# Attention block: sign-flipped logits with a min-reduce into the exponential, previous-block mask by affine_select, smaller constants table

A Trainium2 kernel in Tile, reviewed for correctness before it was run.

## The reference

~~~python
import jax, jax.numpy as jnp
from jax import lax
import numpy as np
D_MODEL = 1024
BATCH = 1
SEQ = 1024
DEPTH = 2
N_A_LAYERS = DEPTH // 2
N_B_LAYERS = DEPTH - N_A_LAYERS
CHUNK = 128
A_WIDTH = 2 * D_MODEL
A_GROUPS = 8
A_GROUP_CH = A_WIDTH // A_GROUPS
HEAD_DIM = 64
N_Q_HEADS = D_MODEL // HEAD_DIM
N_KV_HEADS = 4
Q_PER_KV = N_Q_HEADS // N_KV_HEADS
B_WIDTH = N_Q_HEADS * HEAD_DIM
KV_WIDTH = N_KV_HEADS * HEAD_DIM
WINDOW = 128
BLOCK = 128
EPS = 1e-6
kernel_name = "yoco_gmlp_swa_sink_hybrid"
def rms_norm(x, g):
    xf = x.astype(jnp.float32)
    y = xf * lax.rsqrt(jnp.mean(xf * xf, axis=-1, keepdims=True) + EPS)
    return (y * g.astype(jnp.float32)).astype(x.dtype)
def layer_norm(x, g, b):
    xf = x.astype(jnp.float32)
    mu = jnp.mean(xf, axis=-1, keepdims=True)
    var = jnp.mean(jnp.square(xf - mu), axis=-1, keepdims=True)
    y = (xf - mu) * lax.rsqrt(var + EPS)
    return (y * g.astype(jnp.float32) + b.astype(jnp.float32)).astype(x.dtype)
def alibi_slopes(n_heads):
    return jnp.asarray(np.array([2.0 ** (-8.0 * (h + 1) / n_heads) for h in range(n_heads)], dtype=np.float32))
def gmlp_mixer(h, w_in, ln_g, ln_b, w_s, b_s, w_out):
    bsz, s_len, _ = h.shape
    u, v, z = jnp.split(h @ w_in, 3, axis=-1)
    u = jax.nn.gelu(u)
    v = layer_norm(jax.nn.gelu(v), ln_g, ln_b)
    n_chunks = s_len // CHUNK
    v = v.reshape(bsz, n_chunks, CHUNK, A_GROUPS, A_GROUP_CH)
    causal = jnp.tril(jnp.ones((CHUNK, CHUNK), dtype=bool))
    w_causal = jnp.where(causal[None], w_s, 0.0).astype(v.dtype)
    s = jnp.einsum('gts,bnsgc->bntgc', w_causal, v) + b_s.T[:, :, None].astype(v.dtype)
    s = s.reshape(bsz, s_len, A_WIDTH)
    y = u * s * jax.nn.silu(z)
    return y @ w_out
def swa_mixer(h, k, v, w_in, sinks, w_out):
    bsz, s_len, _ = h.shape
    q, z = jnp.split(h @ w_in, 2, axis=-1)
    q = q * (HEAD_DIM ** -0.5)
    n_blocks = s_len // BLOCK
    q_blocks = q.reshape(bsz, n_blocks, BLOCK, N_KV_HEADS, Q_PER_KV, HEAD_DIM).transpose(1, 0, 2, 3, 4, 5)
    pad = jnp.zeros((bsz, BLOCK, N_KV_HEADS, HEAD_DIM), k.dtype)
    k_pad = jnp.concatenate([pad, k], axis=1)
    v_pad = jnp.concatenate([pad, v], axis=1)
    r = jnp.arange(BLOCK)[:, None]
    c = jnp.arange(2 * BLOCK)[None, :]
    dist = BLOCK + r - c
    in_window = (dist >= 0) & (dist < WINDOW)
    slopes = alibi_slopes(N_Q_HEADS).reshape(N_KV_HEADS, Q_PER_KV)
    alibi = -slopes[:, :, None, None] * dist.astype(jnp.float32)
    sink = sinks.astype(jnp.float32).reshape(N_KV_HEADS, Q_PER_KV)[None, :, :, None]
    def block_fn(args):
        i, qb = args
        start = i * BLOCK
        kb = lax.dynamic_slice_in_dim(k_pad, start, 2 * BLOCK, axis=1)
        vb = lax.dynamic_slice_in_dim(v_pad, start, 2 * BLOCK, axis=1)
        logits = jnp.einsum('btkgd,bskd->bkgts', qb, kb).astype(jnp.float32) + alibi
        valid = in_window & ((start - BLOCK + c) >= 0)
        logits = jnp.where(valid, logits, -jnp.inf)
        m = jnp.maximum(jnp.max(logits, axis=-1), sink)
        p = jnp.exp(logits - m[..., None])
        denom = jnp.sum(p, axis=-1) + jnp.exp(sink - m)
        o = jnp.einsum('bkgts,bskd->btkgd', p.astype(vb.dtype), vb).astype(jnp.float32)
        o = o / denom.transpose(0, 3, 1, 2)[..., None]
        return o.astype(h.dtype)
    out = lax.map(block_fn, (jnp.arange(n_blocks), q_blocks))
    out = out.transpose(1, 0, 2, 3, 4, 5).reshape(bsz, s_len, B_WIDTH)
    y = out * jax.nn.silu(z)
    return y @ w_out
def setup_inputs(seed: int = 0) -> dict:
    key = jax.random.key(seed)
    ks = jax.random.split(key, 20)
    f32 = jnp.float32
    nrm = lambda k, shape, scale: jax.random.normal(k, shape, f32) * scale
    x = jax.random.normal(ks[0], (BATCH, SEQ, D_MODEL), f32)
    a_w_in = nrm(ks[1], (N_A_LAYERS, D_MODEL, 3 * A_WIDTH), D_MODEL ** -0.5)
    a_ln_g = 1.0 + nrm(ks[2], (N_A_LAYERS, A_WIDTH), 0.05)
    a_ln_b = nrm(ks[3], (N_A_LAYERS, A_WIDTH), 0.02)
    a_w_s = nrm(ks[4], (N_A_LAYERS, A_GROUPS, CHUNK, CHUNK), CHUNK ** -0.5)
    a_b_s = 1.0 + nrm(ks[5], (N_A_LAYERS, A_GROUPS, CHUNK), 0.1)
    a_w_out = nrm(ks[6], (N_A_LAYERS, A_WIDTH, D_MODEL), A_WIDTH ** -0.5)
    a_pre_g = 1.0 + nrm(ks[7], (N_A_LAYERS, D_MODEL), 0.05)
    a_post_g = 1.0 + nrm(ks[8], (N_A_LAYERS, D_MODEL), 0.05)
    kv_norm_g = 1.0 + nrm(ks[9], (D_MODEL,), 0.05)
    w_k = nrm(ks[10], (D_MODEL, KV_WIDTH), D_MODEL ** -0.5)
    w_v = nrm(ks[11], (D_MODEL, KV_WIDTH), D_MODEL ** -0.5)
    b_w_in = nrm(ks[12], (N_B_LAYERS, D_MODEL, 2 * B_WIDTH), D_MODEL ** -0.5)
    b_sinks = nrm(ks[13], (N_B_LAYERS, N_Q_HEADS), 0.5)
    b_w_out = nrm(ks[14], (N_B_LAYERS, B_WIDTH, D_MODEL), B_WIDTH ** -0.5)
    b_pre_g = 1.0 + nrm(ks[15], (N_B_LAYERS, D_MODEL), 0.05)
    b_post_g = 1.0 + nrm(ks[16], (N_B_LAYERS, D_MODEL), 0.05)
    return {"x": x, "a_w_in": a_w_in, "a_ln_g": a_ln_g, "a_ln_b": a_ln_b, "a_w_s": a_w_s,
            "a_b_s": a_b_s, "a_w_out": a_w_out, "a_pre_g": a_pre_g, "a_post_g": a_post_g,
            "kv_norm_g": kv_norm_g, "w_k": w_k, "w_v": w_v, "b_w_in": b_w_in, "b_sinks": b_sinks,
            "b_w_out": b_w_out, "b_pre_g": b_pre_g, "b_post_g": b_post_g}
def reference(x, a_w_in, a_ln_g, a_ln_b, a_w_s, a_b_s, a_w_out, a_pre_g, a_post_g,
              kv_norm_g, w_k, w_v, b_w_in, b_sinks, b_w_out, b_pre_g, b_post_g):
    bsz, s_len, _ = x.shape
    h = x
    k_shared = None
    v_shared = None
    for layer in range(DEPTH):
        if layer < N_A_LAYERS:
            i = layer
            y = gmlp_mixer(rms_norm(h, a_pre_g[i]), a_w_in[i], a_ln_g[i], a_ln_b[i],
                           a_w_s[i], a_b_s[i], a_w_out[i])
            h = h + rms_norm(y, a_post_g[i])
            if layer == N_A_LAYERS - 1:
                kv_in = rms_norm(h, kv_norm_g)
                k_shared = (kv_in @ w_k).reshape(bsz, s_len, N_KV_HEADS, HEAD_DIM)
                v_shared = (kv_in @ w_v).reshape(bsz, s_len, N_KV_HEADS, HEAD_DIM)
        else:
            j = layer - N_A_LAYERS
            y = swa_mixer(rms_norm(h, b_pre_g[j]), k_shared, v_shared,
                          b_w_in[j], b_sinks[j], b_w_out[j])
            h = h + rms_norm(y, b_post_g[j])
    return h
_drawn_inputs = setup_inputs
def setup_inputs(seed=0):
    import zlib
    import numpy as np
    out = dict(_drawn_inputs(seed))
    spreads = {}
    factors = {'a_ln_b': 5.672}
    for name, (base, spread) in spreads.items():
        noise = np.random.default_rng([zlib.crc32(name.encode()), seed]).standard_normal(out[name].shape)
        drawn = base * np.exp(spread * noise) if base else spread * noise
        out[name] = __import__('jax').numpy.asarray(drawn.astype(out[name].dtype))
    for name, factor in factors.items():
        out[name] = (out[name] * factor).astype(out[name].dtype)
    return out
~~~

## The kernel before

This version passed the check below.

Parts that the change does not touch are left out, as marked.

~~~python
from contextlib import ExitStack
import concourse.bass as bass
import concourse.tile as tile
from concourse import mybir
from concourse._compat import with_exitstack
F32 = mybir.dt.float32
F32R = mybir.dt.float32r
BF16 = mybir.dt.bfloat16
U32 = mybir.dt.uint32
AF = mybir.ActivationFunctionType
ALU = mybir.AluOpType
P = 128
D = 1024
S = 1024
TH = 512
NH = S // TH
KT = D // P
AW = 2048
CT = AW // P
G = 8
NB = S // P
EPS = 1e-6
G_PRE, G_LNG, G_LNB, G_KV, G_BPRE = 0, 8, 24, 40, 48
N_GAIN = 56
C_ID, C_BIAS, C_MERGE, C_PREV, C_QS = 0, 128, 640, 768, 896
N_CONST = 898
def step(*gens):
    for g in gens:
        next(g, None)
def chain(*gens):
    for g in gens:
        yield from g
def drain(g):
    for _ in g:
        pass
@with_exitstack
def tile_yoco(
    ctx: ExitStack,
    tc: tile.TileContext,
    x: bass.AP,
    xT: bass.AP,
    wv_in: bass.AP,
    wuz_in: bass.AP,
    wo_a: bass.AP,
    gains: bass.AP,
    a_post: bass.AP,
    b_post: bass.AP,
    ws_t: bass.AP,
    bs: bass.AP,
    wkv: bass.AP,
    wqz: bass.AP,
    wo_b: bass.AP,
    sinks: bass.AP,
    consts: bass.AP,
    out: bass.AP,
):
    nc = tc.nc
    PS = bass.MemoryType.PSUM
    big = ctx.enter_context(tc.tile_pool(name="big", bufs=1))
    const = ctx.enter_context(tc.tile_pool(name="const", bufs=1))
    wpool = ctx.enter_context(tc.tile_pool(name="wpool", bufs=2))
    st = ctx.enter_context(tc.tile_pool(name="st", bufs=2))
    psum = ctx.enter_context(tc.tile_pool(name="psum", bufs=4, space=PS))
    dram = ctx.enter_context(tc.tile_pool(name="dram", bufs=1, space=bass.MemoryType.DRAM))
    def bank(tag, name):
        return psum.tile([P, 512], F32, tag=tag, name=name)
    h1d = [[dram.tile([P, D], F32, name=f"h1d{h}_{t}") for t in range(4)] for h in range(NH)]
    gn = const.tile([P, N_GAIN], F32, name="gn")
    nc.scalar.dma_start(out=gn, in_=gains)
    ident = const.tile([P, P], F32, name="ident")
    ones = const.tile([P, P], F32, name="ones")
    nc.vector.memset(ones, 1.0)
    small = const.tile([P, 5], F32, name="small")
# ... lines 74 to 76 left out
    def raw_tile(name):
        return wpool.tile([P, 1024], F32, tag="raw", name=f"raw_{name}", bufs=3)
    def wload(src, name):
        raw = raw_tile(name)
        nc.sync.dma_start(out=raw, in_=src)
        return raw
    def split(hi, lo, src):
        nc.scalar.activation(hi, src, AF.Copy)
        nc.vector.tensor_tensor(lo, src, hi.bitcast(F32), ALU.subtract)
    def split_scaled(hi, lo, src, g):
        nc.scalar.activation(hi, src, AF.Copy, scale=g)
        nc.vector.scalar_tensor_tensor(lo, src, g, hi.bitcast(F32), ALU.mult, ALU.subtract)
    class Weights:
        def __init__(self):
            self.order = []
            q, z = ([(wqz[i, m], "q") for m in range(8)] for i in range(2))
            kv = [(wkv[kp], f"kv{kp}") for kp in range(4)]
            self.order += q + kv + z + kv + q + z
            self.order += [(wo_b[gd, cp], "") for gd in range(2) for cp in range(4)]
            self.raw, self.done, self.at = [], [], 0
        def load(self, i):
            while len(self.raw) <= min(i, len(self.order) - 1):
                n = len(self.raw)
                src, kind = self.order[n]
                self.raw.append(wload(src, f"w{n}"))
        def split(self, i):
            while len(self.done) <= min(i, len(self.order) - 1):
# ... lines 104 to 106 left out
                hi = wpool.tile([P, 1024], F32R, tag="whi", name=f"whi{n}")
                lo = wpool.tile([P, 1024], F32R, tag="wlo", name=f"wlo{n}")
                halves = [slice(kk * 512, kk * 512 + 512) for kk in range(2)]
                if kind == "q":
                    rv = raw.rearrange("p (k c) -> p k c", k=KT)
                    g = gn[:, G_BPRE:G_BPRE + KT].unsqueeze(2).broadcast_to([P, KT, P])
                    nc.gpsimd.tensor_tensor(rv, rv, g, ALU.mult)
                if kind[:2] == "kv":
                    for kk, cs in enumerate(halves):
                        split_scaled(hi[:, cs], lo[:, cs], raw[:, cs], gain(G_KV, 2 * int(kind[2:]) + kk))
# ... lines 117 to 137 left out
    def pair(tag, name):
        return (big.tile([P, KT, TH], F32R, tag=tag + "a", name=name + "_hi"),
                big.tile([P, KT, TH], F32R, tag=tag + "b", name=name + "_lo"))
    def rstd(dst, ss, name, n=4):
        nc.vector.tensor_scalar(dst, ss, 1.0 / D, EPS, ALU.mult, ALU.add)
        nc.gpsimd.tensor_tensor(dst, dst, nhalf[:, :n], ALU.pow)
    def sumsq(acc, src, name):
        j = st.tile([P, src.shape[-1]], BF16, tag="junk", name=f"junk_{name}", bufs=1)
        nc.scalar.activation(j, src, AF.Square, accum_out=acc)
    def load_tok(src, name):
        t = st.tile([P, D], F32, tag="xt", name=name)
        nc.sync.dma_start(out=t, in_=src)
        return t
    def xrow(h, t):
        return x[h * TH + t * P:h * TH + (t + 1) * P, :]
    HT = KT // 2
    def add(out, a, b, op, eng=None):
        (eng or nc.vector).tensor_tensor(out, a, b, op)
    def copy(out, a):
# ... lines 157 to 165 left out
    def raw_of(pool, tag, bufs):
        return lambda name: pool.tile([P, 1024], F32, tag=tag, name=f"{tag}_{name}", bufs=bufs)
    def pair_of(pool, t, bufs):
        return lambda name: [pool.tile([P, 1024], F32R, tag=t + e, name=f"{t}{e}_{name}", bufs=bufs)
# ... lines 170 to 174 left out
    def load(t, src):
        nc.sync.dma_start(out=t, in_=src)
        return t
    def sum_tile(name):
        return st.tile([P, 1024], F32, tag="xt", name=name)
    SLOT = {1: "P2a", 2: "P2b", 6: "P0a", 5: "P0b", 7: "P3a", 4: "P3b"}
    T = {}
    def t_alloc(m):
        if m in SLOT:
            t = big.tile([P, 2, HT, TH], F32R, tag=SLOT[m], name=f"T{m}")
            T[m] = (t[:, 0], t[:, 1])
        else:
            T[m] = tuple(big.tile([P, HT, TH], F32R, tag=f"P1_{i}", name=f"T{m}_{i}") for i in range(2))
    rx = [const.tile([P, 4], F32, name=f"rx{h}") for h in range(NH)]
    r1 = [const.tile([P, 4], F32, name=f"r1_{h}") for h in range(NH)]
    mv = const.tile([P, NB, 2], F32, name="mv")
    ve = const.tile([P, NB], F32, name="ve")
    vd = dram.tile([NB, P, AW], F32, name="vd")
    td = {m: dram.tile([8, P, TH], F32, name=f"td{m}") for m in range(1, 8)}
    def x_stats(h, raws):
        ss = const.tile([P, 4], F32, name=f"ssx{h}")
# ... lines 196 to 202 left out
    bc = const.tile([P, NH, TH], F32, tag="gpost", name="bc")
    def broadcast_rstd():
        for h in range(NH):
            dg = sum_tile(f"dg{h}")[:, 0:512].rearrange("p (a b) -> p a b", a=4)
            for j in range(4):
                nc.vector.tensor_scalar(dg[:, j], ident, rx[h][:, j:j + 1], None, ALU.mult)
            ps = bank("s", f"bc{h}")
            nc.tensor.matmul(ps, lhsT=ones, rhs=dg.rearrange("p a b -> p (a b)"), start=True, stop=True)
            copy(bc[:, h], ps)
    uv_ctx = ExitStack()
    uv = uv_ctx.enter_context(tc.tile_pool(name="uv", bufs=1, reuse_waits="tile"))
    def shared(i, shape, dtype, name):
        return uv.tile(shape, dtype, tag=f"shared{i}", name=name)
    def v_layer(ahead):
        vp_ctx = ExitStack()
        vp = vp_ctx.enter_context(tc.tile_pool(name="vp", bufs=1, reuse_waits="tile"))
# ... lines 219 to 221 left out
        xa = big.tile([P, 2, HT, TH], F32, tag="P3b", name="xa")
        xb = big.tile([P, HT, TH], F32, tag="P1_1", name="xb")
        tch = big.tile([P, HT, TH], F32, tag="P1_0", name="tch")
        sch = None
        def xload(dst, l, j, k0, n):
            src = xT[(l * HT + k0) * P:(l * HT + k0 + n) * P, j * TH:(j + 1) * TH]
            nc.sync.dma_start(out=dst[:, k0:k0 + n], in_=src.rearrange("(k p) t -> p k t", p=P))
        def g(l, k):
            return gain(G_PRE, l * HT + k)
        def x22(u, name):
            r = raws.take(name).rearrange("p (k t) -> p k t", k=2)
            src = xT[(HT + 2 * u) * P:(HT + 2 * u + 2) * P, TH:2 * TH]
            nc.sync.dma_start(out=r, in_=src.rearrange("(k p) t -> p k t", p=P))
            return r
        def t_split(m, u, src):
            ks = slice(2 * u, 2 * u + 2)
            split(T[m][0][:, ks], T[m][1][:, ks], src)
        def t_prep(m, u):
# ... lines 240 to 247 left out
            elif m == 5:
                for k in ks:
                    nc.scalar.activation(xa[:, 0, k], xa[:, 0, k], AF.Copy, scale=g(0, k))
                    nc.vector.scalar_tensor_tensor(tch[:, k], xa[:, 1, k], g(0, k), xa[:, 0, k],
                                                   ALU.mult, ALU.subtract)
                t_split(m, u, tch[:, ks[0]:ks[0] + 2])
            elif m == 6:
                r = x22(u, f"x22a{u}")
                for i, k in enumerate(ks):
                    nc.vector.scalar_tensor_tensor(tch[:, k], r[:, i], g(1, k), tch[:, k], ALU.mult, ALU.subtract)
                t_split(m, u, tch[:, ks[0]:ks[0] + 2])
            elif m == 7:
# ... lines 260 to 262 left out
            elif m == 4:
                for k in ks:
                    nc.vector.scalar_tensor_tensor(tch[:, k], xb[:, k], g(1, k), tch[:, k], ALU.mult, ALU.subtract)
                t_split(m, u, tch[:, ks[0]:ks[0] + 2])
            else:
# ... lines 268 to 288 left out
        stats = vp.tile([P, NB, 4, 6], F32, name="bst")
# ... lines 290 to 293 left out
        def done(out, src, i, j, t, Q):
            nc.scalar.activation(out, src, AF.Gelu_apprx_tanh, scale=rx[j][:, t:t + 1])
            emit(out, i, j, t, Q)
        ORDER = (1, 2, 5, 6, 7, 4, 3)
        steps = [(Q, m, u) for Q in range(2) for m in ORDER for u in range(2)]
        ready = {}
        def prep(n):
# ... lines 301 to 304 left out
            if (m, u) == (5, 0):
                sch = big.tile([P, HT, TH], F32, tag="P1_2", name=f"sch{Q}")
# ... lines 307 to 329 left out
        side = chain(x_stats(0, raws), x_stats(1, raws))
        bank_b = bank_c = None
        ahead = iter(ahead)
        a1, e6, e67 = [], None, []
        for n, (Q, m, u) in enumerate(steps):
            if u == 0:
# ... lines 336 to 362 left out
            for t in range(4):
# ... lines 364 to 370 left out
                elif m == 6:
                    if t == 0:
                        e6 = big.tile([P, 4, TH], F32, tag="P1_3", name=f"ve6_{Q}")
# ... lines 374 to 383 left out
                elif m == 3:
                    add(e6[:, t], e6[:, t], ps[t], ALU.add)
                    done(e6[:, t], e6[:, t], 0, 1, t, Q)
            late = {6: (a1, 0), 4: (e67, 1)}.get(m) if Q == 0 else None
            if late:
                for t in range(4):
# ... lines 390 to 394 left out
        for t in range(NB):
            nc.vector.bn_aggr(mv[:, t], stats[:, t].rearrange("p a b -> p (a b)"))
        nc.vector.tensor_scalar(ve, mv[:, :, 1], EPS, None, ALU.add)
        nc.gpsimd.tensor_tensor(ve, ve, nhalf[:, 0:1].broadcast_to([P, NB]), ALU.pow)
        vp_ctx.close()
    def uz_layer():
# ... lines 401 to 425 left out
        def prep2(q):
# ... lines 427 to 432 left out
            s3, s4 = f2[:, 0:512], f2[:, 512:1024]
            add(s1, a21, a22, ALU.add, nc.gpsimd)
            add(s2, s1, a11, ALU.subtract, nc.gpsimd)
            hi, lo = split_piece(pieces, f, f"g2_{q}")
            for i, m in enumerate((6, 5)):
                ops[q][m] = (hi[:, i * 512:(i + 1) * 512], lo[:, i * 512:(i + 1) * 512])
            add(s3, a11, a21, ALU.subtract, nc.gpsimd)
            add(s4, a12, s2, ALU.subtract, nc.gpsimd)
            raws[q] = (f2, a22)
        def prep3(q):
# ... lines 443 to 449 left out
        def product(q, m, ps, first):
            hi, lo = ops[q][m]
            for k in range(HT):
                cs = slice(k * P, (k + 1) * P)
                mm3(ps, hi[:, cs], lo[:, cs], T[m][0][:, k], T[m][1][:, k], first and k == 0, k == HT - 1)
        def scale(s, j):
            add(s, s, bc[:, j], ALU.mult)
        grp = {}
        def group_consts(g):
            d = grp[g] = {}
            d["vg"] = vg = big.tile([P, NB, 256], F32, tag="P1_2", name=f"vg{g}")
            nc.sync.dma_start(out=vg, in_=vd[:, :, g * 256:(g + 1) * 256].rearrange("n p c -> p n c"))
            d["wc"] = wc = up.tile([P, P], F32, tag="wc", name=f"wc{g}", bufs=2)
            nc.sync.dma_start(out=wc, in_=ws_t[:, g])
            bsb = up.tile([P, P], F32, tag="bsb", name=f"bsb{g}", bufs=1)
            nc.sync.dma_start(out=bsb, in_=bs[g * P:(g + 1) * P].partition_broadcast(P))
            nc.gpsimd.affine_select(wc, wc, [[1, P]], ALU.is_ge, 0.0, base=0, channel_multiplier=-1)
            ps = bank("s", f"rb{g}")[:, 0:P]
            nc.tensor.matmul(ps, lhsT=ones, rhs=wc, start=True, stop=True)
            d["t1"] = []
            for i in range(2):
                t1 = up.tile([P, P], F32, tag=f"t1{i}", name=f"t1_{g}{i}", bufs=1)
                nc.vector.scalar_tensor_tensor(t1, ps, gain(G_LNB, 2 * g + i), bsb, ALU.mult, ALU.add)
                d["t1"].append(t1)
        def normalise(g):
            vg = grp[g]["vg"]
            for n in range(NB):
                nc.vector.tensor_scalar(vg[:, n], vg[:, n], mv[:, n, 0:1], ve[:, n:n + 1], ALU.subtract, ALU.mult)
        def spatial(g, i, j):
            d = grp[g]
# ... lines 480 to 484 left out
            nc.vector.scalar_tensor_tensor(psv, psv, gain(G_LNG, 2 * g + i),
                                           d["t1"][i].unsqueeze(1).broadcast_to([P, 4, P]), ALU.mult, ALU.add)
            u = d[0][i, j]
            add(u, u, ps, ALU.mult)
        def finish(g, i, j):
            z = grp[g][1][i, j]
            nc.scalar.activation(z, z, AF.Silu)
            add(z, z, grp[g][0][i, j], ALU.mult)
            m = {(0, 0): 1, (1, 0): 2, (1, 1): 3}.get((i, j))
            if m:
                nc.sync.dma_start(out=td[m][g], in_=z)
        def sums(g):
            z = grp[g][1]
            for m, d, a, b in ((5, (0, 1), (0, 1), (0, 0)), (6, (1, 1), (1, 1), (0, 1)),
                               (7, (0, 0), (1, 1), (0, 0)), (4, (1, 0), (1, 0), (1, 1))):
                add(z[d], z[a], z[b], ALU.subtract, nc.gpsimd)
                nc.sync.dma_start(out=td[m][g], in_=z[d])
        def second(q, c):
            a = bank("s", f"ua{q}")
            product(q, 2, a, True)
            add(c[0, 0], c[0, 0], a, ALU.add)
            scale(c[0, 0], 0)
        fetch(0)
        yield
# ... lines 509 to 513 left out
        up = up_ctx.enter_context(tc.tile_pool(name="up", bufs=1, reuse_waits="tile"))
        more = up.tile([P, 6, TH], F32, name="uz_slots")
        four = big.tile([P, 4, TH], F32, tag="P1_3", name="uz_slots4")
        slots += [more[:, i] for i in range(6)] + [four[:, i] for i in range(4)]
        group_consts(0)
        fetch(1)
        prev = None
        for q in range(len(quads) + 1):
            live = q < len(quads)
# ... lines 523 to 530 left out
            if q > 0:
                pg, pz, pb, pcc, pc = prev
                product(q - 1, 4, pb, False)
                pc[1, 0] = slot()
                add(pc[1, 0], pb, bc[:, 0], ALU.mult)
                if pz:
                    finish(pg, 1, 0)
# ... lines 538 to 541 left out
            if q > 0:
                product(q - 1, 3, pcc, False)
                add(pc[0, 1], pc[0, 1], pcc, ALU.add)
                scale(pc[0, 1], 1)
                if pz:
                    finish(pg, 0, 1)
                    sums(pg)
                    del grp[pg]
                else:
                    for i in range(2):
                        for j in range(2):
                            nc.scalar.activation(pc[i, j], pc[i, j], AF.Gelu_apprx_tanh)
                del ops[q - 1]
            if not live:
# ... lines 556 to 577 left out
            add(c[1, 1], c[1, 1], cc, ALU.add)
            scale(c[1, 1], 1)
            if zz:
                finish(g, 1, 1)
# ... lines 582 to 588 left out
    def post_gain(src, name):
        g = const.tile([P, D], F32, tag="gpost", name=name)
        nc.sync.dma_start(out=g, in_=src.partition_broadcast(P))
        return g
    def yo_alloc(tags, name):
        t = [big.tile([P, 2, D], F32, tag=f"P1_{i}", name=f"{name}_{i}") for i in tags]
        return [t[i // 2][:, i % 2] for i in range(4)]
    def load_tok(src, name):
        t = st.tile([P, D], F32, tag="xt", name=name)
        nc.sync.dma_start(out=t, in_=src)
        return t
    def evac_out(yo, ss, ps, t, gd, gp, name):
        cs = slice(gd * 512, gd * 512 + 512)
        sumsq(ss[:, gd, t:t + 1], ps, f"{name}_{gd}_{t}")
        nc.vector.tensor_tensor(yo[:, cs], ps, gp[:, cs], ALU.mult)
    def chain_a(h, yo, ss, xs=None):
        r = const.tile([P, 4], F32, tag="rpa", name=f"rpa{h}")
        nc.vector.tensor_tensor(r, ss[:, 0], ss[:, 1], ALU.add)
        rstd(r, r, f"pa{h}")
        s1 = const.tile([P, 4], F32, tag="s1", name=f"s1_{h}")
        for t in range(4):
            xt = xs[t] if xs else load_tok(xrow(h, t), f"xa{h}_{t}")
            nc.vector.scalar_tensor_tensor(yo[t], yo[t], r[:, t:t + 1], xt, ALU.mult, ALU.add)
            nc.sync.dma_start(out=h1d[h][t], in_=yo[t])
            sumsq(s1[:, t:t + 1], yo[t], f"h1{h}_{t}")
            yield
        rstd(r1[h], s1, f"h1{h}")
        yield
    def norm_h1(h, n, yo=None):
        for t in range(4):
            if yo is None:
                xt = load_tok(h1d[h][t], f"hb{h}_{t}")
                src = xt
            else:
                xt = st.tile([P, D], F32, tag="xt", name=f"hb{h}_{t}")
                src = yo[t]
            nc.vector.tensor_scalar(xt, src, r1[h][:, t:t + 1], None, ALU.mult)
            yield
            for kq in range(2):
                ps = bank("s", f"nt{h}_{t}_{kq}").rearrange("p (k t) -> p k t", k=4)
                for k in range(4):
                    c = (kq * 4 + k) * P
                    nc.tensor.transpose(ps[:, k], xt[:, c:c + P], ident)
                sl = (slice(None), slice(kq * 4, kq * 4 + 4), slice(t * P, (t + 1) * P))
                split(n[0][sl], n[1][sl], ps)
            yield
    def out_layer():
        op_ctx = ExitStack()
        op = op_ctx.enter_context(tc.tile_pool(name="op", bufs=1, reuse_waits="tile"))
        gp = post_gain(a_post, "gpa")
        sch = op.tile([P, 8, TH], F32, name="scho")
        hl = [big.tile([P, 4, 1024], F32R, tag=t, name=f"ohilo{t}") for t in ("P0a", "P0b")]
        more = [big.tile([P, 4, 1024], F32, tag=t, name=f"oraw{t}") for t in ("P2a", "P2b")]
# ... lines 642 to 658 left out
        def s_prep(m, u):
# ... lines 660 to 663 left out
            if m == 6:
                add(s, s, r, ALU.subtract, nc.gpsimd)
            elif m == 7:
                d = tmps.take(f"o{m}{u}")
                add(d, r, s, ALU.subtract, nc.gpsimd)
                s = d
            elif m == 5:
# ... lines 671 to 677 left out
            if m == 2:
                a22 = s_raws.take(f"o1_{u}")
                fetch(a22, u, 1, 1)
                add(s_view(u), s_view(u), a22, ALU.add, nc.gpsimd)
            return split_piece(s_pieces, s, f"s{m}{u}")
        steps = [(m, u) for m in (1, 2, 6, 7, 4, 5, 3) for u in range(4)]
        ready = {}
        def prep(n):
            if n < len(steps):
                ready[n] = (t_prep(*steps[n]), s_prep(*steps[n]))
        yo = [None, None]
        ss = [const.tile([P, 2, 4], F32, name=f"ssa{h}") for h in range(2)]
        side = iter(())
        half = [slice(0, 512), slice(512, 1024)]
        def done(t, i, j, dst):
            sumsq(ss[j][:, i, t:t + 1], dst, f"oa{i}{j}_{t}")
            add(dst, dst, gp[:, half[i]], ALU.mult)
        prep(0)
        prep(1)
        for u in range(4):
            fetch(s_view(u), u, 1, 0)
        for n, (m, u) in enumerate(steps):
            if (m, u) == (4, 0):
                xs = [load(op.tile([P, D], F32, tag="xo", name=f"xo{t}", bufs=2) if t > 1 else
                           st.tile([P, D], F32, tag="xt", name=f"xo{t}"), xrow(0, t)) for t in range(4)]
# ... lines 703 to 734 left out
                    copy(yo[1][t][:, half[1]], ps[t])
                elif m == 4:
                    evac_out(yo[0][t], ss[0], ps[t], t, 1, gp, "oa10")
                elif m == 5:
                    dst = yo[1][t][:, half[1]]
                    add(dst, dst, ps[t], ALU.add)
                    done(t, 1, 1, dst)
                else:
                    dst = yo[1][t][:, half[0]]
                    add(dst, dst, ps[t], ALU.add)
                    done(t, 0, 1, dst)
            if m == 4:
                n0 = pair("P3", "n0")
                side = chain(chain_a(0, yo[0], ss[0], xs), iter(range(2)), norm_h1(0, n0, yo[0]))
        drain(side)
        op_ctx.close()
        return n0, yo[1], ss[1]
    warm = bank("s", "warm")
    for _ in range(8):
        nc.tensor.matmul(warm[:, 0:P], lhsT=ones, rhs=ones, start=True, stop=True)
    nc.scalar.dma_start(out=ident, in_=consts[:, C_ID:C_ID + P])
    uz = uz_layer()
    v_layer(uz)
    drain(uz)
    uv_ctx.close()
    n0, yo, ss = out_layer()
    bp = ctx.enter_context(tc.tile_pool(name="bp", bufs=1))
    bias = bp.tile([P, 4, P], F32, name="bias")
    nc.sync.dma_start(out=bias.rearrange("p a b -> p (a b)"), in_=consts[:, C_BIAS:C_BIAS + 512])
    mrg = bp.tile([P, P], F32, name="mrg")
    nc.sync.dma_start(out=mrg, in_=consts[:, C_MERGE:C_MERGE + P])
    mprev = bp.tile([P, P], F32, name="mprev")
    nc.sync.dma_start(out=mprev, in_=consts[:, C_PREV:C_PREV + P])
    neg = bp.tile([P, P], F32, name="neg")
    nc.vector.memset(neg, -1e30)
    kh = [bp.tile([P, 2, S], F32R, name=f"kh{i}") for i in range(2)]
    kl = bp.tile([P, 2, S], F32R, name="kl")
    qsc = bp.tile([P, 2], F32, name="qsc")
    nc.sync.dma_start(out=qsc, in_=consts[:, C_QS:C_QS + 2])
    snk = bp.tile([P, 4, 4], F32, name="snk")
    nc.sync.dma_start(out=snk.rearrange("p a b -> p (a b)"), in_=sinks.partition_broadcast(P))
    half = [slice(0, 64), slice(64, P)]
    vt = big.tile([P, NB, 256], F32, tag="P1_1", name="vt")
    def qz_tile(h, which, m, n):
        hi, lo = wnext()
        ps = bank("mm", f"qz{h}_{which}_{m}")
        for k in range(KT):
            cs = slice(k * P, (k + 1) * P)
            mm3(ps, hi[:, cs], lo[:, cs], n[0][:, k], n[1][:, k], k == 0, k == KT - 1)
            if k % 2 == 1 and k < KT - 1:
                yield
        return ps
    def q_phase(h, n, q):
        for m in range(8):
            ps = yield from qz_tile(h, 0, m, n)
            for par in range(2):
                rw, ot = half[par], half[1 - par]
                g = qsc[rw, m // 4:m // 4 + 1]
                nc.scalar.activation(q[par][rw, m], ps[rw], AF.Copy, scale=g)
                nc.vector.scalar_tensor_tensor(q[par][ot, m], ps[rw], g, q[par][rw, m].bitcast(F32),
                                               ALU.mult, ALU.subtract)
            yield
    def z_phase(h, n, z, m0, m1):
        for m in range(m0, m1):
            ps = yield from qz_tile(h, 1, m, n)
            zt = z[m // 4]
            nc.scalar.activation(zt[:, m % 4], ps, AF.Copy)
            if m % 2 == 1:
                zs = zt[:, m % 4 - 1:m % 4 + 1]
                nc.scalar.activation(zs, zs, AF.Silu)
            yield
    def kv_phase(h, n):
        pk = [bank("mm", f"pk{h}_{i}") for i in range(2)]
# ... lines 808 to 825 left out
        for i in range(2):
            for par in range(2):
                rw, ot = half[par], half[1 - par]
                nc.scalar.activation(kh[par][rw, i, hs], pk[i][rw], AF.Copy)
                nc.scalar.activation(kh[par][ot, i, hs], pk[i][rw], AF.Copy)
                nc.vector.tensor_tensor(kl[rw, i, hs], pk[i][rw], kh[par][rw, i, hs].bitcast(F32), ALU.subtract)
            nc.vector.tensor_copy(vt[:, h * 4 + 2 * i:h * 4 + 2 * i + 2].rearrange("p a b -> p (a b)"), pv[i])
    class Unit:
        def __init__(self, b, p, gp, q, z):
            self.b, self.p, self.gp, self.q, self.z = b, p, gp, q, z
            self.id = f"{b}_{p}_{gp}"
        def scores(self):
            b, p, gp, q = self.b, self.p, self.gp, self.q
            bs_ = slice((b % 4) * P, (b % 4 + 1) * P)
            w0 = 0 if b > 0 else P
            pr = bp.tile([P, 4, P + 1], F32, tag="pr", name=f"pr{self.id}", bufs=2)
            mx = bp.tile([P, 2, 2], F32, tag="mx", name=f"mx{self.id}", bufs=2)
            nc.vector.tensor_copy(pr[:, :, P].rearrange("p (a b) -> p a b", a=2),
                                  snk[:, 2 * p:2 * p + 2, 2 * gp:2 * gp + 2])
            pss = []
            for par in range(2):
                pss.append(bank("s", f"s{self.id}_{par}").rearrange("p (g s) -> p g s", g=2))
            ks = slice(b * P - P + w0, (b + 1) * P)
            for g in range(2):
                m = p * 4 + gp * 2 + g
                for par in range(2):
                    nc.tensor.matmul(pss[par][:, g, w0:256], lhsT=q[par][:, m, bs_], rhs=kh[par][:, p, ks],
                                     start=g == 0, stop=False, skip_group_check=True)
            for g in range(2):
                m = p * 4 + gp * 2 + g
                for par in range(2):
                    rw = half[par]
                    nc.tensor.matmul(pss[par][:, g, w0:256], lhsT=q[par][rw, m, bs_], rhs=kl[rw, p, ks],
                                     start=False, stop=g == 1, skip_group_check=True)
            for par in range(2):
                ps = pss[par]
                c = ps[:, :, P:256]
                nc.vector.copy_predicated(c, mrg.bitcast(U32).unsqueeze(1).broadcast_to([P, 2, P]),
                                          ps[:, :, 0:P] if b > 0 else neg.unsqueeze(1).broadcast_to([P, 2, P]))
                kv = 2 * p + par
                for g in range(2):
                    gg = 2 * gp + g
                    nc.vector.tensor_tensor_reduce(pr[:, 2 * par + g, 0:P], c[:, g], bias[:, gg], 4.0 ** -kv,
                                                   snk[:, kv, gg:gg + 1], ALU.add, ALU.max, mx[:, par, g:g + 1])
            nm = bp.tile([P, 2, 2], F32, tag="nm", name=f"nm{self.id}", bufs=2)
            dn = bp.tile([P, 2, 2], F32, tag="dn", name=f"dn{self.id}", bufs=2)
            nc.vector.tensor_scalar(nm, mx, -1.0, None, ALU.mult)
            for i in range(4):
                nc.scalar.activation(pr[:, i], pr[:, i], AF.Exp, bias=nm[:, i // 2, i % 2:i % 2 + 1],
                                     accum_out=dn[:, i // 2, i % 2:i % 2 + 1])
            self.pr, self.dn = pr, dn
        def normalise(self):
            dn, pv = self.dn, self.pr[:, :, 0:P]
            nc.vector.reciprocal(dn, dn)
            nc.vector.tensor_tensor(pv, pv, dn.rearrange("p a b -> p (a b)").unsqueeze(2).broadcast_to([P, 4, P]),
                                    ALU.mult)
        def transposes(self):
            pt = bank("s", f"pt{self.id}")
            for i in range(4):
                nc.tensor.transpose(pt[:, i * P:(i + 1) * P], self.pr[:, i, 0:P], ident)
            ptv = pt.rearrange("p (a b) -> p a b", a=4)
            self.pc = pc = bp.tile([P, 4, P], F32, tag="pc", name=f"pc{self.id}")
            nc.scalar.activation(pc, ptv, AF.Copy)
            nc.gpsimd.affine_select(pc, pc, [[0, 4], [1, P]], ALU.is_ge, 0.0, base=0, channel_multiplier=-1)
            if self.b > 0:
                self.pp = bp.tile([P, 4, P], F32, tag="pp", name=f"pp{self.id}")
                nc.vector.tensor_tensor(self.pp, ptv, mprev.unsqueeze(1).broadcast_to([P, 4, P]), ALU.mult)
        def values(self):
            b, p, gp, q, z = self.b, self.p, self.gp, self.q, self.z
            bs_ = slice((b % 4) * P, (b % 4 + 1) * P)
            o = bank("s", f"o{self.id}")
            for par in range(2):
                kv = 2 * p + par
                rw = slice(par * 64, par * 64 + 64)
                gs = slice(2 * par, 2 * par + 2)
                vs = slice(kv * 64, kv * 64 + 64)
                nc.tensor.matmul(o[rw, 0:256], lhsT=vt[:, b, vs],
                                 rhs=self.pc[:, gs].rearrange("p a b -> p (a b)"), start=True, stop=b == 0)
                if b > 0:
                    nc.tensor.matmul(o[rw, 0:256], lhsT=vt[:, b - 1, vs],
                                     rhs=self.pp[:, gs].rearrange("p a b -> p (a b)"), start=False, stop=True)
            ms = slice(p * 4 + gp * 2, p * 4 + gp * 2 + 2)
            yt = bp.tile([P, 2, P], F32, tag="pp", name=f"yt{self.id}")
            nc.vector.tensor_tensor(yt, o[:, 0:256].rearrange("p (a b) -> p a b", a=2),
                                    z[p][:, gp * 2:gp * 2 + 2, bs_], ALU.mult)
            split(q[0][:, ms, bs_], q[1][:, ms, bs_], yt)
    def attn(h, q, z, fill, total, late=0):
        taken = [0, 0]
        n = 30 if late else 36
        def more():
            taken[0] += 1
            while taken[1] < min(total, total * taken[0] / n) + late * max(0, taken[0] - n):
                taken[1] += 1
                step(fill)
        units = [Unit(b, p, gp, q, z) for p in range(2) for gp in range(2) for b in range(4 * h, 4 * h + 4)]
        for i in range(len(units) + 2):
            if i < len(units):
                units[i].scores()
# ... lines 924 to 931 left out
    def out_b0(y, yo, gp):
        ss = const.tile([P, 2, 4], F32, tag="ss", name="ssb0")
# ... lines 934 to 949 left out
    def final(h, t, yo, ss):
        er = const.tile([P, 2], F32, tag="ef", name=f"ef{h}_{t}", bufs=2)
        e, r = er[:, 0:1], er[:, 1:2]
        nc.vector.tensor_scalar(e, ss[:, 0, t:t + 1], 1.0 / D, EPS, ALU.mult, ALU.add)
        nc.vector.tensor_scalar(r, ss[:, 1, t:t + 1], 1.0 / D, e, ALU.mult, ALU.add)
        nc.gpsimd.tensor_tensor(r, r, nhalf[:, 0:1], ALU.pow)
        xt = load_tok(h1d[h][t], f"hf{h}_{t}")
        for i in range(2):
            cs = slice(i * 512, i * 512 + 512)
            nc.vector.scalar_tensor_tensor(yo[:, cs], yo[:, cs], r, xt[:, cs], ALU.mult, ALU.add)
            if (h, t) == (1, 3) or i == 1:
                cs = cs if (h, t) == (1, 3) else slice(0, D)
                nc.sync.dma_start(out=out[h * TH + t * P:h * TH + (t + 1) * P, cs], in_=yo[:, cs])
    def out_b1(y, yo, gp, ss0, yo0):
        ss = const.tile([P, 2, 4], F32, tag="ss", name="ssb1")
# ... lines 965 to 993 left out
    z0, z1 = ([big.tile([P, 4, TH], F32, tag=f"P1_{2 * i}", name=f"z{h}_{i}") for i in range(2)]
# ... lines 995 to 1005 left out
        ss = yield from out_b0(q0, yo, gp)
        yield from out_b1(q1, yo_alloc((1, 2), "yb1"), gp, ss, yo)
    fill = chain(z_phase(1, n1, z1, 2, 8), tail())
    attn(1, q1, z1, fill, 56, 2)
    drain(fill)
def _layouts(i):
    import numpy as np
    def c(a):
        return np.ascontiguousarray(a)
    f = np.float32
    w = i["a_w_in"][0]
    v = w[:, 2048:4096].reshape(4, 2, P, 4, 512).transpose(3, 0, 2, 1, 4).reshape(4, 4, P, 1024)
    uz = np.stack([w[:, 0:2048], w[:, 4096:6144]])
    uz = uz.reshape(2, 8, P, 16, P).transpose(0, 3, 2, 1, 4).reshape(2, 16, P, 1024)
    wo = i["a_w_out"][0].reshape(8, 2, P, 2, 512).transpose(3, 0, 2, 1, 4).reshape(2, 8, P, 1024)
    gains = np.concatenate([a.reshape(-1, P) for a in (
        i["a_pre_g"][0], i["a_ln_g"][0], i["a_ln_b"][0], i["kv_norm_g"], i["b_pre_g"][0])]).T
    wst = i["a_w_s"][0].transpose(2, 0, 1)
    kv = np.concatenate([i["w_k"], i["w_v"]], axis=1)
    kv = kv.reshape(4, 2, P, 512).transpose(0, 2, 1, 3).reshape(4, P, 1024)
    qz = i["b_w_in"][0].reshape(8, P, 2, 2, 2, 4, 64).transpose(2, 3, 5, 1, 0, 4, 6).reshape(2, 8, P, 1024)
    wob = i["b_w_out"][0].reshape(2, 2, 4, 64, D).transpose(0, 2, 1, 3, 4)
    wob = wob.reshape(4, 2, P, 2, 512).transpose(3, 0, 2, 1, 4).reshape(2, 4, P, 1024)
    r = np.arange(P)[:, None]
    j = np.arange(P)[None, :]
    dist = np.where(j <= r, r - j, r - j + P).astype(f)
    slopes = np.array([2.0 ** (-8.0 * (h + 1) / 16) for h in range(4)], f)
    cst = np.zeros((P, N_CONST), f)
    cst[:, C_ID:C_ID + P] = np.eye(P, dtype=f)
    cst[:, C_BIAS:C_BIAS + 512] = (-slopes[None, :, None] * dist[:, None, :]).reshape(P, 512)
    cst[:, C_MERGE:C_MERGE + P] = (j > r).astype(f)
    cst[:, C_PREV:C_PREV + P] = (r > j).astype(f)
    for p in range(2):
        cst[0:64, C_QS + p] = 0.125 * 4.0 ** (2 * p)
        cst[64:P, C_QS + p] = 0.125 * 4.0 ** (2 * p + 1)
    return {
        "x": c(i["x"][0]), "xT": c(i["x"][0].T), "wv_in": c(v), "wuz_in": c(uz), "wo_a": c(wo),
        "gains": c(gains), "a_post": c(i["a_post_g"][0]), "b_post": c(i["b_post_g"][0]),
        "ws_t": c(wst), "bs": c(i["a_b_s"][0].reshape(-1)), "wkv": c(kv), "wqz": c(qz), "wo_b": c(wob),
        "sinks": c(i["b_sinks"][0]), "consts": cst,
    }
def kernel(**inputs):
    import numpy as _np
    import concourse.bacc as _bacc
    import concourse.tile as _tile
    from concourse import mybir as _mybir
    from concourse.bass_utils import run_bass_kernel_spmd as _run
    nc = _bacc.Bacc("TRN2", target_bir_lowering=False, num_devices=1)
    arrays, args = {}, []
    for name, a in _layouts({k: _np.asarray(v) for k, v in inputs.items()}).items():
        arrays[f"in_{name}_dram"] = a
        args.append(nc.dram_tensor(f"in_{name}_dram", a.shape, _mybir.dt.from_np(a.dtype), kind="ExternalInput").ap())
    args.append(nc.dram_tensor("out_0_dram", (S, D), F32, kind="ExternalOutput").ap())
    with _tile.TileContext(nc) as tc:
        tile_yoco(tc, *args)
    r = _run(nc, [arrays], core_ids=[0])
    return _np.ascontiguousarray(r.results[0]["out_0_dram"])[None]
~~~

## The change

The attention units now keep logits negated: the fused reduce scales by `-(4.0 ** -kv)` and takes a min against a negated sink, so its result is already the bias that the exponential needs, and `scale=-1.0` restores the sign. This removes the `nm` tile and one vector instruction per unit. The previous-block probabilities are masked on GpSimd from the SBUF copy `pc` instead of by a vector multiply out of PSUM. The mask table `mprev` and its columns in `consts` are therefore dropped.

~~~diff
--- before.py
+++ after.py
@@ -21,10 +21,10 @@
 NB = S // P
 EPS = 1e-6
 G_PRE, G_LNG, G_LNB, G_KV, G_BPRE = 0, 8, 24, 40, 48
 N_GAIN = 56
-C_ID, C_BIAS, C_MERGE, C_PREV, C_QS = 0, 128, 640, 768, 896
-N_CONST = 898
+C_ID, C_BIAS, C_MERGE, C_QS = 0, 128, 640, 768
+N_CONST = 770
 def step(*gens):
     for g in gens:
         next(g, None)
 def chain(*gens):
@@ -762,18 +762,17 @@
     bias = bp.tile([P, 4, P], F32, name="bias")
     nc.sync.dma_start(out=bias.rearrange("p a b -> p (a b)"), in_=consts[:, C_BIAS:C_BIAS + 512])
     mrg = bp.tile([P, P], F32, name="mrg")
     nc.sync.dma_start(out=mrg, in_=consts[:, C_MERGE:C_MERGE + P])
-    mprev = bp.tile([P, P], F32, name="mprev")
-    nc.sync.dma_start(out=mprev, in_=consts[:, C_PREV:C_PREV + P])
     neg = bp.tile([P, P], F32, name="neg")
     nc.vector.memset(neg, -1e30)
     kh = [bp.tile([P, 2, S], F32R, name=f"kh{i}") for i in range(2)]
     kl = bp.tile([P, 2, S], F32R, name="kl")
     qsc = bp.tile([P, 2], F32, name="qsc")
     nc.sync.dma_start(out=qsc, in_=consts[:, C_QS:C_QS + 2])
     snk = bp.tile([P, 4, 4], F32, name="snk")
     nc.sync.dma_start(out=snk.rearrange("p a b -> p (a b)"), in_=sinks.partition_broadcast(P))
+    nc.vector.tensor_scalar(snk, snk, -1.0, None, ALU.mult)
     half = [slice(0, 64), slice(64, P)]
     vt = big.tile([P, NB, 256], F32, tag="P1_1", name="vt")
     def qz_tile(h, which, m, n):
         hi, lo = wnext()
@@ -864,15 +863,13 @@
                                           ps[:, :, 0:P] if b > 0 else neg.unsqueeze(1).broadcast_to([P, 2, P]))
                 kv = 2 * p + par
                 for g in range(2):
                     gg = 2 * gp + g
-                    nc.vector.tensor_tensor_reduce(pr[:, 2 * par + g, 0:P], c[:, g], bias[:, gg], 4.0 ** -kv,
-                                                   snk[:, kv, gg:gg + 1], ALU.add, ALU.max, mx[:, par, g:g + 1])
-            nm = bp.tile([P, 2, 2], F32, tag="nm", name=f"nm{self.id}", bufs=2)
+                    nc.vector.tensor_tensor_reduce(pr[:, 2 * par + g, 0:P], c[:, g], bias[:, gg], -(4.0 ** -kv),
+                                                   snk[:, kv, gg:gg + 1], ALU.add, ALU.min, mx[:, par, g:g + 1])
             dn = bp.tile([P, 2, 2], F32, tag="dn", name=f"dn{self.id}", bufs=2)
-            nc.vector.tensor_scalar(nm, mx, -1.0, None, ALU.mult)
             for i in range(4):
-                nc.scalar.activation(pr[:, i], pr[:, i], AF.Exp, bias=nm[:, i // 2, i % 2:i % 2 + 1],
+                nc.scalar.activation(pr[:, i], pr[:, i], AF.Exp, bias=mx[:, i // 2, i % 2:i % 2 + 1], scale=-1.0,
                                      accum_out=dn[:, i // 2, i % 2:i % 2 + 1])
             self.pr, self.dn = pr, dn
         def normalise(self):
             dn, pv = self.dn, self.pr[:, :, 0:P]
@@ -885,12 +882,12 @@
                 nc.tensor.transpose(pt[:, i * P:(i + 1) * P], self.pr[:, i, 0:P], ident)
             ptv = pt.rearrange("p (a b) -> p a b", a=4)
             self.pc = pc = bp.tile([P, 4, P], F32, tag="pc", name=f"pc{self.id}")
             nc.scalar.activation(pc, ptv, AF.Copy)
-            nc.gpsimd.affine_select(pc, pc, [[0, 4], [1, P]], ALU.is_ge, 0.0, base=0, channel_multiplier=-1)
             if self.b > 0:
                 self.pp = bp.tile([P, 4, P], F32, tag="pp", name=f"pp{self.id}")
-                nc.vector.tensor_tensor(self.pp, ptv, mprev.unsqueeze(1).broadcast_to([P, 4, P]), ALU.mult)
+                nc.gpsimd.affine_select(self.pp, pc, [[0, 4], [-1, P]], ALU.is_ge, 0.0, base=-1, channel_multiplier=1)
+            nc.gpsimd.affine_select(pc, pc, [[0, 4], [1, P]], ALU.is_ge, 0.0, base=0, channel_multiplier=-1)
         def values(self):
             b, p, gp, q, z = self.b, self.p, self.gp, self.q, self.z
             bs_ = slice((b % 4) * P, (b % 4 + 1) * P)
             o = bank("s", f"o{self.id}")
@@ -1033,9 +1030,8 @@
     cst = np.zeros((P, N_CONST), f)
     cst[:, C_ID:C_ID + P] = np.eye(P, dtype=f)
     cst[:, C_BIAS:C_BIAS + 512] = (-slopes[None, :, None] * dist[:, None, :]).reshape(P, 512)
     cst[:, C_MERGE:C_MERGE + P] = (j > r).astype(f)
-    cst[:, C_PREV:C_PREV + P] = (r > j).astype(f)
     for p in range(2):
         cst[0:64, C_QS + p] = 0.125 * 4.0 ** (2 * p)
         cst[64:P, C_QS + p] = 0.125 * 4.0 ** (2 * p + 1)
     return {
~~~

## The check

The check is the build for the chip, then a run in the instruction-level simulator with its race detector on. The run must end, and the outputs must be finite and agree with the reference within bounds. The ways it can end:

A. it passes
B. a data race: two accesses to the same memory (SBUF, PSUM or DRAM) that nothing orders, a PSUM bank conflict among them
C. a semaphore race: a wait that different increments can meet, or an increment or clear that is not ordered with a wait and can change what the wait sees
D. deadlock or hang: instructions wait on each other for ever, whether the build finds the cycle, the simulator stops, or the run times out
E. NaN or inf turns up in an output or on the way
F. wrong values: finite, but they differ from the reference by more than the check allows
G. a read of memory that was never written or still holds another tile's data, or an access out of bounds
H. the build refuses the kernel: no space, an operand or instruction that the hardware rules do not allow, or a check of the builder such as low-precision accumulation
I. the chip stops the program with an error

## The review, before the run

**Sign algebra.** `snk` is loaded by DMA and then negated once in place; Tile orders the two through the tile. The reduce now writes `pr = -(c + bias) * 4^-kv`, which is −logit. With `ALU.min` and the initial value −sink it gives `mx = min(-logit, -sink) = -m`. The activation computes `exp(-1 * pr + mx) = exp(logit - m)`. Column `P` of `pr` is copied from the negated `snk`, so it becomes `exp(sink - m)` and still enters `accum_out`. Every use of `snk` shown (the copy and the reduce's start value) wants the negated form.

**Does the accumulator see the scaled value?** If it ignored the scale, a min over unscaled logits would be useless. The earlier version settles this. For kv = 3 the unscaled maximum is 64 times a logit of about 2.5, near 150. `exp(2.5 - 150)` underflows in fp32, so the denominators would have been zero. That version passed, so the reduction runs on the scaled output. A moderate error in `m` would cancel in the normalisation anyway.

**Masked entries in block 0.** `neg` is −1e30, so `pr` becomes about +1e30·4^-kv. The min ignores it, and the exponential of a huge negative number is 0. No infinity appears, because 1e30 is well inside fp32.

**`mx` lifetime.** It is now read by ScalarE rather than by the `nm` instruction. It has `bufs=2`, and the reduce two units later waits for the four `Exp` instructions. `nm` had the same wait before, so there is no new cycle.

**Masks.** `pc` has the key on partition p and the query on free index j. The new select keeps `-1 + p - j >= 0`, that is p > j, exactly the old `(r > j)` table. The pattern `[[0, 4], [-1, P]]` matches the `[P, 4, P]` tile. The current-block select still keeps j ≥ p.

**Order on `pc`.** ScalarE writes the raw copy, the `pp` select reads it, and the in-place select on `pc` follows in the code. Reversing the last two would zero the wanted entries. They are in the right order, and Tile records the write-after-read. Each partition is read and written by the same GpSimd core, so the lack of a barrier between the cores does not matter. Both operands are in SBUF, so GpSimd does not touch PSUM.

**Tag `pp`, one slot, shared with `yt`.** The first write of `pp` moves from VectorE to GpSimd; the sequence of tiles in the tag is unchanged. `pp` waits for the readers of the preceding tile in the slot. The `pc` select now waits behind `pp`, but the readers that free the slot do not depend on this unit's `pc`. Cross-engine release waits come from Tile. For b = 0 no `pp` is made, and `values` skips it with `if b > 0`.

**PSUM.** `pt` is now read by ScalarE alone, so it is freed sooner and one reader of the bank disappears. The score and output banks are unchanged.

**Constants.** Identity is 0–127, bias 128–639, merge 640–767, `C_QS` 768–769, and `N_CONST = 770`. The host writes the same columns that the kernel loads. No shown line still uses `mprev`, `C_PREV` or `nm`.

**Numerics.** Multiplying by −1 is exact, and ScalarE applies the affine step as one fused multiply-add, so the exponent argument is as before. The select replaces a multiply by 0 or 1. SBUF use falls.

**Least trusted place.** `ALU.min` as the second op of `tensor_tensor_reduce`, with a negative scale, is a new form of an instruction seen only with max. Negative `base` and step in `affine_select` come next, followed by the hidden lines of `attn`.

Chances: A 93%, B 1%, C 0.5%, D 1%, E 1%, F 1.5%, G 0.5%, H 1%, I 0.5%.
Forecast: A

## The result

The version passed the check.

## An earlier try

An earlier version of this change failed with a data race:

~~~text
PsumBankConflict: PSUM bank conflict (core 0): PE WRITE(o1_0_0_5881) and the earlier PE WRITE(o1_0_0_5881) both use PSUM bank 1, partitions 0-31, and nothing orders them: the earlier instruction is PE instruction #3402 and engine PE is only synchronized with PE instructions through #3366. PSUM collision: two Tensor Engine matmuls from different row tiles (stationary operands at SBUF partitions 0 and 64, tiling mode 64x64) write the same PSUM bank quadrant (partitions 0-63 and 0-63) without ordering. The PE array runs different row tiles of one tiling mode concurrently; on trn2 this is NRT error 1004 (PSUM_COLLISION) at 4 or more fp32 columns per matmul and silently wrong sums at 1-2 columns. Order the two with a semaphore wait, or put them on different banks. (neuron-cc's scheduler fences such pairs, in a pass concourse does not run; Tile serializes the accesses to each PSUM bank.)
Prior Instruction I-5884 :  PE Matmult out=[dt.float32@o1_0_0_5881_set:[[512, 64], [128, 2], [1, 64]]] in=[dt.float32@pm1_0_0_5817_set:[[256, 64], [1, 128]], dt.float32@vt_4973_set:[[2048, 64], [1, 64]]] start_tensor_calc=False stop_tensor_calc=False tile_size=(64, 64) tile_position=(0, 0) 
[cut]
~~~

From that version to this one:

~~~diff
--- before.py
+++ after.py
@@ -757,33 +757,29 @@
     v_layer(uz)
     drain(uz)
     uv_ctx.close()
     n0, yo, ss = out_layer()
     bp = ctx.enter_context(tc.tile_pool(name="bp", bufs=1))
     bias = bp.tile([P, 4, P], F32, name="bias")
     nc.sync.dma_start(out=bias.rearrange("p a b -> p (a b)"), in_=consts[:, C_BIAS:C_BIAS + 512])
     mrg = bp.tile([P, P], F32, name="mrg")
     nc.sync.dma_start(out=mrg, in_=consts[:, C_MERGE:C_MERGE + P])
-    neg = bp.tile([P, 1], F32, name="neg")
+    neg = bp.tile([P, P], F32, name="neg")
     nc.vector.memset(neg, -1e30)
     kh = [bp.tile([P, 2, S], F32R, name=f"kh{i}") for i in range(2)]
     kl = bp.tile([P, 2, S], F32R, name="kl")
     qsc = bp.tile([P, 2], F32, name="qsc")
     nc.sync.dma_start(out=qsc, in_=consts[:, C_QS:C_QS + 2])
     snk = bp.tile([P, 4, 4], F32, name="snk")
     nc.sync.dma_start(out=snk.rearrange("p a b -> p (a b)"), in_=sinks.partition_broadcast(P))
     nc.vector.tensor_scalar(snk, snk, -1.0, None, ALU.mult)
     half = [slice(0, 64), slice(64, P)]
     vt = big.tile([P, NB, 256], F32, tag="P1_1", name="vt")
-    vt8 = bp.tile([P, 256], F32, name="vt8")
-    nc.vector.memset(vt[half[1], 0], 0.0)
-    def vrows(sh, i, cs):
-        return vt[half[sh], i, cs] if i < NB else vt8[half[sh], cs]
     def qz_tile(h, which, m, n):
         hi, lo = wnext()
         ps = bank("mm", f"qz{h}_{which}_{m}")
         for k in range(KT):
             cs = slice(k * P, (k + 1) * P)
             mm3(ps, hi[:, cs], lo[:, cs], n[0][:, k], n[1][:, k], k == 0, k == KT - 1)
             if k % 2 == 1 and k < KT - 1:
                 yield
         return ps
@@ -826,27 +822,19 @@
                         hi[:, vs], lo[:, vs], k == 0 and t4 % 2 == 0, k == KT - 1 and t4 % 2 == 1)
                 yield
         hs = slice(h * TH, (h + 1) * TH)
         for i in range(2):
             for par in range(2):
                 rw, ot = half[par], half[1 - par]
                 nc.scalar.activation(kh[par][rw, i, hs], pk[i][rw], AF.Copy)
                 nc.scalar.activation(kh[par][ot, i, hs], pk[i][rw], AF.Copy)
                 nc.vector.tensor_tensor(kl[rw, i, hs], pk[i][rw], kh[par][rw, i, hs].bitcast(F32), ALU.subtract)
-            b = h * 4 + 2 * i
-            pvv = pv[i].rearrange("p (a b) -> p a b", a=2)
-            lo, up = half
-            nc.scalar.activation(vt[lo, b:b + 2], pvv[lo], AF.Copy)
-            if b + 2 < NB:
-                nc.vector.tensor_copy(vt[up, b + 1:b + 3], pvv[up])
-            else:
-                nc.vector.tensor_copy(vt[up, b + 1], pvv[up, 0])
-                nc.vector.tensor_copy(vt8[up], pvv[up, 1])
+            nc.vector.tensor_copy(vt[:, h * 4 + 2 * i:h * 4 + 2 * i + 2].rearrange("p a b -> p (a b)"), pv[i])
     class Unit:
         def __init__(self, b, p, gp, q, z):
             self.b, self.p, self.gp, self.q, self.z = b, p, gp, q, z
             self.id = f"{b}_{p}_{gp}"
         def scores(self):
             b, p, gp, q = self.b, self.p, self.gp, self.q
             bs_ = slice((b % 4) * P, (b % 4 + 1) * P)
             w0 = 0 if b > 0 else P
             pr = bp.tile([P, 4, P + 1], F32, tag="pr", name=f"pr{self.id}", bufs=2)
@@ -889,46 +877,38 @@
             nc.vector.tensor_tensor(pv, pv, dn.rearrange("p a b -> p (a b)").unsqueeze(2).broadcast_to([P, 4, P]),
                                     ALU.mult)
         def transposes(self):
             pt = bank("s", f"pt{self.id}")
             for i in range(4):
                 nc.tensor.transpose(pt[:, i * P:(i + 1) * P], self.pr[:, i, 0:P], ident)
             ptv = pt.rearrange("p (a b) -> p a b", a=4)
             self.pc = pc = bp.tile([P, 4, P], F32, tag="pc", name=f"pc{self.id}")
             nc.scalar.activation(pc, ptv, AF.Copy)
-            self.pm = pm = bp.tile([P, 4, 64], F32, tag="pm", name=f"pm{self.id}")
-            for sh in range(2):
-                rw = half[sh]
-                d = pc[rw, :, rw]
-                sg = 1 - 2 * sh
-                if sh or self.b > 0:
-                    nc.gpsimd.affine_select(pm[rw], d, [[0, 4], [-sg, 64]], ALU.is_gt if sh == 0 else ALU.is_ge,
-                                            0.0, base=0, channel_multiplier=sg)
-                nc.gpsimd.affine_select(d, d, [[0, 4], [sg, 64]], ALU.is_ge if sh == 0 else ALU.is_gt,
-                                        0.0, base=0, channel_multiplier=-sg)
+            if self.b > 0:
+                self.pp = bp.tile([P, 4, P], F32, tag="pp", name=f"pp{self.id}")
+                nc.gpsimd.affine_select(self.pp, pc, [[0, 4], [-1, P]], ALU.is_ge, 0.0, base=-1, channel_multiplier=1)
+            nc.gpsimd.affine_select(pc, pc, [[0, 4], [1, P]], ALU.is_ge, 0.0, base=0, channel_multiplier=-1)
         def values(self):
             b, p, gp, q, z = self.b, self.p, self.gp, self.q, self.z
             bs_ = slice((b % 4) * P, (b % 4 + 1) * P)
             o = bank("s", f"o{self.id}")
-            cols = [slice((2 * p + par) * 64, (2 * p + par) * 64 + 64) for par in range(2)]
-            gs = [slice(2 * par, 2 * par + 2) for par in range(2)]
             for par in range(2):
-                nc.tensor.matmul(o[half[par], 0:256], lhsT=vt[:, b, cols[par]],
-                                 rhs=self.pc[:, gs[par]].rearrange("p a b -> p (a b)"),
-                                 start=True, stop=False, skip_group_check=True)
-            for par in range(2):
-                for sh in range(0 if b > 0 else 1, 2):
-                    ov = o[half[par], 0:256].rearrange("p (a b) -> p a b", a=2)
-                    nc.tensor.matmul(ov[:, :, half[sh]], lhsT=vrows(sh, b + 2 * sh - 1, cols[par]),
-                                     rhs=self.pm[half[sh], gs[par]],
-                                     start=False, stop=sh == 1, skip_group_check=True)
+                kv = 2 * p + par
+                rw = slice(par * 64, par * 64 + 64)
+                gs = slice(2 * par, 2 * par + 2)
+                vs = slice(kv * 64, kv * 64 + 64)
+                nc.tensor.matmul(o[rw, 0:256], lhsT=vt[:, b, vs],
+                                 rhs=self.pc[:, gs].rearrange("p a b -> p (a b)"), start=True, stop=b == 0)
+                if b > 0:
+                    nc.tensor.matmul(o[rw, 0:256], lhsT=vt[:, b - 1, vs],
+                                     rhs=self.pp[:, gs].rearrange("p a b -> p (a b)"), start=False, stop=True)
             ms = slice(p * 4 + gp * 2, p * 4 + gp * 2 + 2)
-            yt = bp.tile([P, 2, P], F32, tag="yt", name=f"yt{self.id}")
+            yt = bp.tile([P, 2, P], F32, tag="pp", name=f"yt{self.id}")
             nc.vector.tensor_tensor(yt, o[:, 0:256].rearrange("p (a b) -> p a b", a=2),
                                     z[p][:, gp * 2:gp * 2 + 2, bs_], ALU.mult)
             split(q[0][:, ms, bs_], q[1][:, ms, bs_], yt)
     def attn(h, q, z, fill, total, late=0):
         taken = [0, 0]
         n = 30 if late else 36
         def more():
             taken[0] += 1
             while taken[1] < min(total, total * taken[0] / n) + late * max(0, taken[0] - n):
~~~

## Which parts matter

Each of these was run through the same check:

- the change without its part at lines 25 to 26 (from `C_ID, C_BIAS, C_MERGE, C_PREV, C_QS = 0, 128, 640, 768, 896`) of the kernel before: passed the check
- the change without its part at lines 868 to 874 (from `nc.vector.tensor_tensor_reduce(pr[:, 2 * par + g, 0:P], c[:, g], bias[`) of the kernel before: gave wrong values ("output 0 (1, 1024, 1024): relative error 7.521e-02 (under 2e-2 is asked for); farthest at (0, 0, 484): 2.2262110710144043 for 3.5399010181427")

## Why

**Three edits tied by one sign.** `snk` is negated once, right after its DMA (`nc.vector.tensor_scalar(snk, snk, -1.0, None, ALU.mult)`). The reduce uses `-(4.0 ** -kv)` with `ALU.min`, so `pr` holds −logit and `mx` holds −m. The exponential takes `bias=mx[...]` and `scale=-1.0`, giving exp(logit − m). Column `P` of `pr` comes from the negated `snk` and becomes exp(sink − m).

A run decides that the negated `snk` needs the other two; no run separates the reduce from the exponential. Without the part that starts at the reduce, `snk` stays negated while the logits stay positive, so the denominators hold exp(−sink − m), with m taken against −sink. That run gave finite wrong values, relative error 7.521e-02 against 2e-2.

**Large numbers.** In block 0, `neg` is −1e30. Scaling by −1/64 for kv = 3 leaves about +1.6e28, which the min ignores and which `scale=-1.0` turns into an exponential of 0. No infinity arises.

**Masks.** `pc` has the key on partition p and the query on j. The new select keeps p − j − 1 ≥ 0, the old `(r > j)` table. With `base=0` each diagonal entry would also weight a value row of block b − 1: finite wrong values (not run).

**Order on `pc`.** The `pp` select reads the raw copy and stands before the in-place select on `pc`; Tile keeps that write after the read. If the two were swapped, one would keep j ≥ p and the other p > j, so `pp` would be all zero (not run). Both run on GpSimd on equal partitions. The Trainium skill, "GPSIMD Engine Reference", warns of stale reads only where another core wrote the partitions.

**Slots.** `pp` and `yt` share one slot in unchanged code order. In `transposes` the in-place select on `pc` now stands behind the `pp` select in the GpSimd queue. The `pp` select may wait for the slot's previous holder, whose readers come from an earlier unit. No cycle was found. `mx` has `bufs=2` and is held until the four `Exp` have read it.

**Output bank.** The earlier try failed here. It split the correction product into 64-row operands, `vrows(sh, ...)` against `self.pm[half[sh], ...]`, both row halves writing `o[half[par]]`. Disjoint columns did not help: the tool names stationary operands at SBUF partitions 0 and 64 whose matmuls write one bank quadrant, with nothing to order them. The tile's name, `o1_0_0`, puts it at b = 1, and the loop `range(0 if b > 0 else 1, 2)` first produces both halves there.

The version that passed uses `vt[:, b, vs]` and `vt[:, b - 1, vs]`, all 128 partitions, so both products into one half of `o` come from the same row tile. The two `par` halves write different quadrants, so the `start=True` of the second leaves the first's sum alone. In `scores` the 64-row products do use different row tiles, but each `par` has its own bank `pss[par]`.

**Constants.** Kernel and host share `C_QS` and `N_CONST`. The run that kept the old offsets passed, so the compaction is neutral.

**Not settled.** The earlier try already had the negated form but stopped on the conflict, so it says nothing of the numbers. No run isolates the new select, and the error of the passing run is not shown.

## On a chip

The simulator pass leaves open how `tensor_tensor_reduce` with `ALU.min` and a negative scale behaves on silicon; nothing shown measures it. The exponential there comes from tables that the Trainium skill, "ScalarE: Activation LUTs", measures at up to 165 ULP on [1,2) and computes at up to 187 ULP over [-10,10], which is small beside a 2e-2 bound.

## The review in hindsight

The forecast was right. The deciding step was tracing the sign through all of its users: "Every use of `snk` shown (the copy and the reduce's start value) wants the negated form." The run without the reduce and exponential part confirms that pairing, since leaving `snk` negated alone gave wrong values.

The argument that the reduction runs on the scaled output also holds. It used the fact that the earlier version passed, and that an unscaled maximum for kv = 3 would have underflowed the denominators.

"The score and output banks are unchanged" is correct and enough for this diff. It does not say why those banks are safe, namely one row tile per output half and one bank per `par` in `scores`, and the first of these is the property which the earlier try broke. The place named as least trusted, the min form and the negative select parameters, turned out sound under this check.

## What to carry to other kernels

When a sign is moved into stored data, list every reader of that data and every constant that feeds the same reduction, and check that each reaches it with the same sign; a half-flipped softmax can stay finite, as in the run here, and then it takes a comparison with a reference to catch it. When a matmul is cut along its contraction rows, check which PSUM bank and quadrants each row tile writes: disjoint columns do not separate them, as the Trainium skill, "PSUM — Partial Sum Buffer", and the earlier try both show. When two masks are cut from one tile and one is in place, check that the in-place one comes last.
